# A change to a kernel

A Trainium2 kernel in raw Bass. Each change is traced through the code before it is run; then its result is given, and at the end why.

## The inputs

From the reference program:

~~~python
D_MODEL = 1024
BATCH = 1
SEQ = 512
DEPTH = 1
HEAD_DIM = 64
Q_BLOCK = 128
A_HEADS = 4
A_PATTERNS = ((128, 1), (512, 4), (2048, 16))
A_GROUPS = 3
A_WIDTH = A_HEADS * HEAD_DIM
B_HEADS = 4
B_WIDTH = B_HEADS * HEAD_DIM
IDX_HEADS = 4
IDX_DIM = 64
TOPK_MAX = 256
C_HEADS = 4
C_WIDTH = C_HEADS * HEAD_DIM
C_LORA_W = 32
C_LORA_A = 32
C_LORA_G = 64
C_LORA_V = 16
C_IN = 3 * C_WIDTH + C_LORA_W + C_LORA_A + C_LORA_G
C_GN_EPS = 64e-5
D_HEADS = 4
D_INNER = D_HEADS * HEAD_DIM
D_GROUPS = 2
D_STATE = 64
D_CONV = 4
D_CHUNK = 128
D_XBC = D_INNER + 2 * D_GROUPS * D_STATE
D_NORM_EPS = 1e-5
N_BRANCH = 4
BRANCH_WIDTH = 256
N_EXPERT_GROUPS = 4
EXPERTS_PER_GROUP = 8
N_EXPERTS = N_EXPERT_GROUPS * EXPERTS_PER_GROUP
TOP_K_EXPERTS = 2
D_EXPERT = 512
MOE_BLOCK = 128
LN_EPS = 1e-5
DEEPNORM_ALPHA = (2 * DEPTH) ** 0.25
DEEPNORM_BETA = (8 * DEPTH) ** -0.25
IN_WIDTH = sum(size for _, size in IN_SEGMENTS)
_first_inputs = first_inputs
_narrow_inputs = first_inputs
def setup_inputs(seed=0):
    out = dict(first_inputs(seed))
    for name, value in second_inputs(seed + 1).items():
        if name != "x":
            out[name + "_2"] = value
    return out
def setup_inputs(seed=0):
    import zlib
    import numpy as np
    out = dict(_drawn_inputs(seed))
    spreads = {}
    factors = {'ctx_2': 8.0,
     'c_ctx_2': 5.579,
     'b_ada_2': 8.0,
     'g_attn_2': 8.0,
     'w_in_2': 3.884,
     'g_qa_2': 8.0,
     'w_uq_2': 8.0,
     'g_kva_2': 8.0,
     'w_ukv_2': 6.491,
     'g_mla_q_2': 8.0,
     'g_mla_k_2': 8.0,
     'g_na_q_2': 8.0,
     'g_na_k_2': 8.0,
     'rpb_2': 8.0,
     'w_mla_o_2': 6.539,
     'w_na_o_2': 4.628,
     'w_out_2': 3.965,
     'g_mlp_2': 6.758}
    for name, (base, spread) in spreads.items():
        noise = np.random.default_rng([zlib.crc32(name.encode()), seed]).standard_normal(out[name].shape)
        drawn = base * np.exp(spread * noise) if base else spread * noise
        out[name] = jnp.asarray(drawn.astype(out[name].dtype))
    for name, factor in factors.items():
        out[name] = (out[name] * factor).astype(out[name].dtype)
    return out
~~~

## The kernel

This version passes the check below. Parts that the changes do not touch are left out, as marked.

~~~python
from contextlib import ExitStack
import concourse.bass as bass
from concourse import mybir
F32 = mybir.dt.float32
I32 = mybir.dt.int32
U32 = mybir.dt.uint32
ALU = mybir.AluOpType
ACT = mybir.ActivationFunctionType
AX = mybir.AxisListType.X
P = 128
BANK = 512
BANKS = 8
T = 512
TT = T // P
D = 1024
DK = D // P
HD = 64
# ... lines 18 to 23 left out
A_G, A_H = 3, 4
A_W = A_H * HD
OFF_A = 0
OFF_B = OFF_A + 3 * A_G * A_W
B_W = 256
OFF_IQ = OFF_B + 3 * B_W
OFF_IK = OFF_IQ + 256
OFF_IW = OFF_IK + 64
OFF_C = OFF_IW + 4
# ... lines 33 to 39 left out
WIDER = 28
# ... lines 41 to 44 left out
        self.nc, self.A, self.out, self.groups = nc, A, out, 0
# ... lines 46 to 51 left out
class Group:
    def __init__(self, pe, evac, on, tile=None, after=(), needs=(), other=None, pool="", reads=(), dma=False, into=None):
        self.dma, self.awaited, self.into, self.bank = dma, None, into, None
        self.pe, self.evac, self.on, self.tile, self.other = pe, evac, on, tile, other
        self.after, self.needs, self.pool, self.reads = tuple(after), tuple(needs), pool, tuple(reads)
class Entry:
    def __init__(self, head, parts, n, turns, masks=None):
        self.head, self.parts, self.n, self.turns, self.masks = head, parts, n, turns, masks
# ... lines 60 to 64 left out
class Signals:
# ... lines 66 to 72 left out
    def close(self):
        self.retired.extend(self._made.values())
        if len(self.retired) > 120:
            self._nc.clear_and_free_semaphores(list(self.retired))
# ... lines 77 to 80 left out
        self.eng, self.sem, self.n = eng, sem, 0
# ... lines 82 to 88 left out
class Stage:
    def __init__(self, nc, name):
        self.nc, self.name = nc, name
    def __enter__(self):
        self.ctx = ExitStack()
        self.sig = Signals(self.nc, self.name)
        return self
    def sb(self, name, shape, dt=F32):
        return self.ctx.enter_context(self.nc.sbuf_tensor(f"{self.name}_{name}", shape, dt))
    def __exit__(self, *e):
        if e[0] is None:
            self.sig.close()
        self.ctx.close()
class Weights:
    def __init__(self, nc, ring, tiles, slots, held, groups_done):
        self.bufs = [ring[:, i, :] for i in range(RING)]
        self.tiles, self.groups_done = tiles, groups_done
        self.slot, self.prior, self.turn = [], [], []
# ... lines 107 to 117 left out
        self.issued, self.taken = 0, 0
        self.last_group = {}
    def view(self, i):
        k, n = self.tiles[i][1:3]
        return self.bufs[self.slot[i]][:, 0:k * n].rearrange("p (k n) -> p k n", k=k)
    def load(self, sp):
        while self.issued < len(self.tiles):
# ... lines 125 to 129 left out
            src, view = self.tiles[i][0], self.view(i)
            src = src(sp) if callable(src) else src
# ... lines 132 to 135 left out
            for x, part in enumerate(parts):
                sp.dma_start(view[:, x * k:(x + 1) * k, :], part).then_inc(self.landed[self.slot[i]], 16)
            self.issued += 1
    def arrived(self, pe, i):
        pe.wait_ge(self.landed[self.slot[i]], 16 * self.turn[i])
def weight_tiles(w, c0, c1, width=BANK):
    k = w.shape[0] // P
    return [(w[:, c:min(c + width, c1)].rearrange("(k p) n -> p k n", p=P), k, min(width, c1 - c))
            for c in range(c0, c1, width)]
def group(pe, evac, on, tile=None, after=(), needs=(), other=None, pool="", reads=(), dma=False, into=None):
    return Group(pe, evac, on, tile, after, needs, other, pool, reads, dma, into)
def spread(groups, work):
    out, done = [], 0
    for i, g in enumerate(groups):
        out.append(g)
        upto = len(work) * (i + 1) // len(groups)
        out += work[done:upto]
        done = upto
    return out
ALL_BANKS = {"": [(b, 1) for b in range(BANKS)]}
LONG_BANKS = {"long": [(b, 1) for b in (6, 7)], "": [(b, 1) for b in range(6)]}
PAIRED_BANKS = {"scores": [(0, 2), (2, 2)], "": [(b, 1) for b in range(4, BANKS)]}
def products(M, name, groups, tiles=0, pools=ALL_BANKS, extra=None):
# ... lines 159 to 163 left out
    tally = {"v": 0, "s": 0, "g": 0}
    made = []
    for g in groups:
        if g.dma:
            g.landed = g.awaited or sig[f"landed{sum(x.dma for x in groups[:groups.index(g)])}"]
# ... lines 169 to 190 left out
        for on in "vsg":
# ... lines 192 to 197 left out
    def over(eng):
        for on in "vs":
            eng.wait_ge(moved[on], tally[on])
    with nc.Block() as block:
# ... lines 202 to 225 left out
        def mover(eng, on):
            link = Chain(eng, sig["chain_" + on])
            for g in groups:
# ... lines 229 to 233 left out
                if g.dma:
# ... lines 235 to 240 left out
            for g in groups:
                if g.dma and g.on == on and g.awaited is None:
# ... lines 243 to 251 left out
            if "scalar" in then:
                then["scalar"](act)
        @block.gpsimd
        def _(pool):
            if extra and "gpsimd" in extra:
                extra["gpsimd"](pool)
            if tally["g"]:
                mover(pool, "g")
            if "gpsimd" in then:
                then["gpsimd"](pool)
    sig.close()
def move(eng, out, in_, scale=None):
    if on_scalar(eng):
        return eng.activation(out, in_, ACT.Copy, scale=1.0 if scale is None else scale)
    if scale is None:
        return eng.tensor_copy(out, in_)
    return eng.tensor_scalar(out, in_, scale, None, ALU.mult)
def matmuls(pe, out, pairs):
    for j, (lhsT, rhs) in enumerate(pairs):
        last = pe.matmul(out, lhsT, rhs, start=(j == 0), stop=(j == len(pairs) - 1))
    return last
def column_groups(M, tile, c0, width, xT, out, on="v", scale=None, rows=T, evac=None, needs=()):
    w = M.weights.view(tile)
    k = w.shape[1]
    groups = []
    for r0 in range(0, rows, BANK):
        n = min(BANK, rows - r0)
        def pe(pe_, bank, r0=r0, n=n):
            return matmuls(pe_, bank[0:width, 0:n],
                           [(w[:, j, c0:c0 + width], xT[:, j, r0:r0 + n]) for j in range(k)])
        def ev(eng, bank, link, r0=r0, n=n):
            if evac:
                return evac(eng, bank[0:width, 0:n], link, r0, n)
            return move(eng, out[:, r0:r0 + n], bank[0:width, 0:n], scale)
        groups.append(group(pe, ev, on, tile, needs=needs))
    return groups
def four_columns(M, tile, c0, xT, parts, on="v"):
    w = M.weights.view(tile)
    def pe(pe_, bank):
        for k in range(DK):
            q = k % 4
            last = pe_.matmul(bank[32 * q:32 * q + 32, :], w[:, k, c0:c0 + 32], xT[:, k, :],
                              start=k < 4, stop=k >= 4)
        return last
    return group(pe, lambda eng, bank, link: move(eng, parts, bank), on, tile)
def picked_rows(M, parts, dst, of, on="v"):
    def pe(pe_, bank):
        for t in range(TT):
            last = pe_.matmul(bank[:, 4 * t:4 * t + 4], parts[:, t * P:(t + 1) * P], M.pick[:, :], start=True, stop=True)
        return last
    return group(pe, lambda eng, bank, link: move(eng, dst, bank[:, 0:4 * TT].rearrange("p (t n) -> p t n", t=TT)),
                 on, needs=(of,))
def picked_columns(M, parts, dst, of, on="v"):
    return group(lambda pe, bank: pe.matmul(bank[0:4, :], M.pick[:, :], parts, start=True, stop=True),
                 lambda eng, bank, link: move(eng, dst, bank[0:4, :]), on, needs=(of,))
def row_groups(M, tile, c0, width, xT, outs, on="vs", rows=T, evac=None, needs=()):
    w = M.weights.view(tile)
    k = w.shape[1]
    groups = []
    for t in range(rows // P):
        def pe(pe_, bank, t=t):
            return matmuls(pe_, bank[:, 0:width],
                           [(xT[:, j, t * P:(t + 1) * P], w[:, j, c0:c0 + width]) for j in range(k)])
        def ev(eng, bank, link, t=t):
# ... lines 316 to 320 left out
def transposes(M, src, dst, rows, cols, on="vs", evac=None, needs=None):
    groups = []
    for j in range(cols):
        for t0 in range(0, rows, 4):
# ... lines 325 to 336 left out
def attend(M, st, name, quads, heads, nk, chunks, bufs=None, pool="scores"):
# ... lines 338 to 342 left out
    scale = st.sb(f"{name}_scale", [P, 4, heads])
# ... lines 344 to 347 left out
    def score(i):
        entries = steps[i][2]
        def pe(pe_, bank):
            for j in range(len(entries[0].parts)):
                for e, entry in enumerate(entries):
                    c0, q, k, n = entry.parts[j]
                    last = pe_.matmul(bank[:, e * BANK + c0:e * BANK + c0 + n], q, k, start=True, stop=True)
            return last
        def mask(dve, bank, link):
# ... lines 357 to 419 left out
    def weigh(q):
        quad = quads[q]
        done = [g for i in range(N) if steps[i][0] == q for g in turned[i]]
        def pe(pe_, bank):
            first, count = set(), {}
# ... lines 425 to 456 left out
    link = Chain(pool, st.sig["made"])
# ... lines 458 to 460 left out
        link(pool.affine_select(out=ap, in_=ap, compare_op=op, fill=fill_value, base=0, pattern=pattern,
                                channel_multiplier=1))
# ... lines 463 to 471 left out
    nc, link = M.nc, Chain(pool, sig["windows"])
    def keep(ap, pattern, base, cm, fill_value):
        link(pool.affine_select(out=ap, in_=ap, compare_op=ALU.is_ge, fill=fill_value, base=base,
                                pattern=pattern, channel_multiplier=cm))
# ... lines 476 to 495 left out
def load_x(M, st):
    sig, ada = st.sig, M.ada
    x_rows = M.mixed[:, :, :, :].rearrange("p i k n -> p (i k n)").rearrange("p (t d) -> p t d", t=TT)
# ... lines 499 to 504 left out
        link = Chain(pool, sig["pick"])
# ... lines 506 to 511 left out
    gs = transposes(M, lambda t, j: x_rows[:, t, j * P:(j + 1) * P],
                    lambda j, t0, n: M.xT[:, j, t0 * P:(t0 + n) * P], TT, DK)
    first = gs[0].pe
    def first_pe(pe, bank):
        pe.wait_ge(sig["ident"], 1)
        pe.wait_ge(sig["x_in"], 16)
        return first(pe, bank)
    gs[0].pe = first_pe
    products(M, "xT", [group(None, ada.silu, "s")] + gs, extra={"sync": sync, "gpsimd": constants})
# ... lines 521 to 527 left out
def class_tokens(x, g, t):
    if g == 0:
        return x[:, t * P:(t + 1) * P]
# ... lines 531 to 540 stand in the diff
        def ev(eng, bank, link, r0, n, g=g, x=x, dst=dst, scale=scale):
            out = dst[:, x, :]
            if g:
# ... lines 544 to 552 stand in the diff
                for j in range(DK):
                    left = class_tokens(M.xT[:, j, :], g, t)
                    ends = dict(start=j == 0, stop=j == DK - 1)
                    if g < 2:
                        last = pe_.matmul(bank[:, 0:A_W], left, w[:, j, c0:c0 + A_W], **ends)
                        continue
                    for c in range(4):
# ... lines 560 to 567 stand in the diff
    for pair in range(2):
        for g, tiles in ((0, (0, 1)), (0, (2, 3)), (1, range(TT)), (2, range(TT))):
            blocks = [b for b in A_BLOCKS if b[0] == g and b[1] in tiles]
            c0 = blocks[0][2]
            heads = (2 * pair, 2 * pair + 1)
            def pe(pe_, bank, pair=pair, g=g, blocks=blocks, c0=c0):
                for _, t, c, n in blocks:
                    for e in range(2):
                        half = slice(e * HD, (e + 1) * HD)
                        k1 = (t + 1) * P
                        last = pe_.matmul(bank[:, e * BANK + c - c0:e * BANK + c - c0 + n],
                                          qT[half, 2 * g + pair, t * P:k1], kT[half, 2 * g + pair, k1 - n:k1],
                                          start=True, stop=True)
                return last
            def masked(dve, bank, link, g=g, tiles=tiles, blocks=blocks, c0=c0, heads=heads):
                m = (band, M.causal, block)[g]
                for e, h in enumerate(heads):
                    for _, t, c, n in blocks:
                        link.post(dve.tensor_tensor_reduce(
                            S[:, h, c:c + n], bank[:, e * BANK + c - c0:e * BANK + c - c0 + n],
                            m[:, m.shape[1] - n:m.shape[1]], 1.0, -3.0e38, ALU.add, ALU.max, top[:, g, t, h:h + 1]))
                dve.wait_ge(link.sem, link.n)
                some = slice(tiles[0], tiles[-1] + 1), slice(heads[0], heads[1] + 1)
                return dve.tensor_scalar(stats[:, g, some[0], some[1], 0], top[:, g, some[0], some[1]], -1.0, None,
# ... lines 592 to 599 left out
            scored = group(pe, masked, "v", pool="scores")
# ... lines 601 to 603 left out
def branch_a_mix(M, st, stats, factor, done):
# ... lines 605 to 609 left out
    def to_natural(x, d):
        return d.rearrange("(i t) c -> i t c", t=TT), x
    def classes(d, q):
# ... lines 613 to 619 stand in the diff
                       stats[:, 1, :, :, :].rearrange("p t h n -> p t (h n)"), done))
    for q in range(4):
        out[1].append(send(classes(dram[1], q),
# ... lines 623 to 658 left out
def branch_a_out(M, st, S, v, factor, ready, oT):
    PT = st.sb("PT", [P, 2, A_COLS])
    gs, weighed = [], []
    scales, turns = [], []
    for h in range(A_H):
        def scale(dve, _, link, h=h):
            s = S[:, h, :]
            dve.tensor_scalar(s[:, 0:P], s[:, 0:P], factor[:, 0, 0, h:h + 1], None, ALU.mult)
            for g, c0, n, t0 in ((0, P, 2 * P, 1), (1, 7 * P, P, 0), (2, 11 * P, P, 0)):
                x = s[:, c0:c0 + (TT - t0) * n].rearrange("p (t n) -> p t n", n=n)
# ... lines 669 to 671 left out
        scales.append(group(None, scale, "v", after=ready))
    order = [0, 1, 2, 3, 4, 5, 6] + list(range(7, 15))
    for h in range(A_H):
        pair, side = h // 2, h % 2
        mine = []
        for a, b in ((0, 4), (4, 7), (7, 11), (11, 15)):
# ... lines 678 to 682 left out
            mine.append(group(pe, lambda eng, bank, link, side=side, a=a, b=b: move(
                eng, PT[:, side, a * P:b * P], bank[:, 0:(b - a) * P]), "sv"[a % 2], needs=(scales[h],),
# ... lines 685 to 688 left out
        def weigh(pe, bank, pair=pair):
# ... lines 690 to 695 left out
            for g, c0 in ((1, 7 * P), (2, 11 * P)):
                for t in range(TT):
                    for x in range(2):
                        h, half = 2 * pair + x, slice(x * HD, (x + 1) * HD)
                        right = PT[:, x, c0 + t * P:c0 + (t + 1) * P]
# ... lines 701 to 704 left out
                                         start=False, stop=g == 2 and t == TT - 1)
            return last
        weighed.append(group(weigh, lambda eng, bank, link, pair=pair: move(eng, oT[:, pair, :], bank), "v",
# ... lines 708 to 752 stand in the diff
            for _ in range(TOPK // 8):
                link(dve.max(top[:, :], s))
# ... lines 755 to 762 stand in the diff
        qk = st.sb("qk", [P, 2, 6, T])
# ... lines 764 to 770 stand in the diff
            band = sa.sb("band", [P, 2 * P])
            block = sa.sb("block", [P, P])
            stats = sa.sb("stats", [P, A_G, TT, A_H, 2])
            factor = sa.sb("factor", [P, A_G, TT, A_H])
            small = sa.sb("small", [WIN, 3, 2 * WIN])
            def masks_and_zeros(pool):
                link = Chain(pool, sa.sig["masks"])
# ... lines 778 to 788 left out
                link(pool.memset(z, 0.0))
                spare = M.y_slot.rearrange("(p n) d -> n p d", n=NBLK)
                for b in range(BLOCKS, NBLK):
# ... lines 792 to 810 stand in the diff
                steps = []
                for t in (t0, t0 + 1):
                    n, entries = (t + 1) * P, []
                    for h in (2 * pair, 2 * pair + 1):
                        half = slice((h % 2) * HD, (h % 2 + 1) * HD)
                        entries.append(Entry(h, [(0, b_qT[half, pair, t * P:n], b_kT[half, pair, 0:n], n)], n,
                                             [(s * P, P, 0, s) for s in range(t + 1)], [(0, n, mask[:, t, 0:n])]))
                        entries[-1].half = t - t0
                    steps.append(entries)
                weigh = [(side, b_v[:, s, (2 * pair + side) * HD:(2 * pair + side + 1) * HD], s, 0, P,
                          P if s > t0 else 0, 2 * P) for s in range(t0 + 2) for side in range(2)]
# ... lines 822 to 828 stand in the diff
    return bass.AP(dram.tensor, dram.offset, [[0, P], [1, n]])
def rwkv_masks(M, st, full, corner, upper, upper_eq, level, eye, reset, heads, pair):
    def masks(pool):
        link = Chain(pool, st.sig["masks"])
# ... lines 833 to 835 left out
        def both(dst, m):
            for p0 in (0, CH):
                link(pool.tensor_copy(dst[p0:p0 + CH, :], m[p0:p0 + CH, p0:p0 + CH]))
        both(eye, M.ident)
# ... lines 840 to 845 left out
        both(corner, upper)
        for i in range(6):
# ... lines 848 to 853 left out
            both(level[:, i, :], full)
# ... lines 855 to 860 left out
def gate_and_out(M, t0, n, xT, oT, merged, sg, tmp, used, halves, gate_fn=None):
    out = []
    width = sg.shape[2]
    for half in range(2):
        wg, wb = M.weights.view(t0 + 2 * half), M.weights.view(t0 + 1)
        for t in range(TT):
            rows = slice(t * P, (t + 1) * P)
            for c in range(0, BANK, width):
                cols = slice(half * BANK + c, half * BANK + c + width)
                slot = len(used) % sg.shape[1]
                s, x = sg[:, slot, :], tmp[:, slot, :]
# ... lines 872 to 879 left out
                def add(dve, bank, link, s=s, x=x, t=t, cols=cols):
                    m = merged[:, t, cols]
                    if halves:
                        link(dve.scalar_tensor_tensor(x, s, 1.0, bank[:, 0:width], ALU.add, ALU.mult))
                        return dve.scalar_tensor_tensor(m, x, 0.5, m, ALU.mult, ALU.add)
                    if n == 0:
                        return dve.tensor_tensor(m, s, bank[:, 0:width], ALU.mult)
                    link(dve.tensor_tensor(x, s, bank[:, 0:width], ALU.mult))
                    return dve.tensor_tensor(m, m, x, ALU.add)
# ... lines 889 to 894 left out
def woven(steps, work):
    out, done = [], 0
    for i, step in enumerate(steps):
# ... lines 898 to 903 left out
def branches(M, oT, merged):
    nc, A = M.nc, M.A
    with Stage(nc, "c_first") as sf:
# ... lines 907 to 919 left out
        pc = big[:, 0:7 * (T + 1)].rearrange("p (c n) -> p c n", c=7)
        def small(sp):
            s = sf.sig["small"]
            for j, n in enumerate(("c_w0", "c_a0", "c_kk", "c_ka", "c_rk")):
# ... lines 924 to 926 left out
            sp.dma_start(lora[32:64, :], A["c_a2"][0]).then_inc(s, 16)
            sp.dma_start(lora[64:P, :], A["c_g2"][0]).then_inc(s, 16)
            sp.wait_ge(s, 9 * 16)
# ... lines 930 to 937 stand in the diff
            work = st.sb("work", [P, 4096 + 2048 + 8192])
            gates = [work[:, 4096 + i * D:4096 + (i + 1) * D].rearrange("p (s n) -> p s n", s=4) for i in range(2)]
            ssm = Ssm(M, st, big, work)
            branch_c(M, st, oT, big, work, pc, level, corner, upper, upper_eq, eye, heads, pair, reset, cols, mu,
                     lora,                    merged, gates, ssm)
            branch_d(M, st, oT, merged, gates, ssm)
def branch_c(M, st, oT, big, work, pc, level, corner, upper, upper_eq, eye, heads, pair, reset, cols, mu, lora,
             merged, gates, ssm):
    A, sig, W = M.A, st.sig, M.weights
# ... lines 947 to 954 left out
    mix, b_hat, k_hat, rk, decay = part(z, 7), *(part(z + 3584 + i * 1024, 2) for i in range(4))
    inv_T, inv, xT, xz = (squares(z + i * 2048) for i in range(4))
# ... lines 957 to 973 left out
    operands, ready = rwkv_operands(M, pc, mu, mix, steps, cols, lora, heads, pair, reset, r_hat, a_hat, b_hat, k_hat,
                                    rk, decay, ends, g_rows, bonus)
    v = mix[:, 4:6, :]
    rows = []
    for src, dst in ((b_hat, b_rows), (k_hat, k_rows), (v, v_rows)):
        rows += transposes(M, lambda c, t, src=src: src[:, c, t * P:(t + 1) * P],
                           lambda t, c0, n, dst=dst: dst[:, t, :], 2, TT, on="s", needs=[ready] * 2)
    outer = []
    for par in range(2):
        def pe_corners(pe, bank, par=par):
            h0 = par * HD
            for x in range(8):
                for c in range(2):
                    at = slice((2 * (x // 2) + c) * CH, (2 * (x // 2) + c + 1) * CH)
# ... lines 988 to 990 left out
        outer.append(group(pe_corners, lambda eng, bank, link, par=par: eng.tensor_tensor(
            MT[:, par, :, :, :].rearrange("p t h n -> p (t h) n"), bank.rearrange("p (x n) -> p x n", n=CH),
            corner[:, :].unsqueeze(1).to_broadcast([P, 8, CH]), ALU.mult), "v", needs=ready, after=ready))
    for dst, left, right, mask in ((NT, k_hat, a_hat, upper),
                                   (RBT, b_hat, r_hat, upper_eq), (RKT, k_hat, r_hat, upper_eq)):
        for par in range(2):
            for t2 in range(0, TT, 2):
                def pe_(pe, bank, left=left, right=right, par=par, t2=t2):
                    for x in range(4):
                        t, hh = t2 + x // 2, x % 2
                        h0, at = par * HD, slice(t * P, (t + 1) * P)
# ... lines 1002 to 1010 left out
    made = tuple(rows + outer)
# ... lines 1012 to 1017 left out
    t0 = W.taken
# ... lines 1019 to 1023 left out
    gs = woven(operands, fill[:a]) + woven([rows[i:i + 2] for i in range(0, 12, 2)] + [outer], []) \
        + woven(inverse, fill[a:b]) + woven(scan, fill[b:] + late[:2]) + woven(output, late[2:]) + turned
    products(M, "c_p", gs, tiles=12, extra={"sync": loads, "gpsimd": ssm.constants, "late": ssm.landed})
def rwkv_operands(M, pc, mu, mix, steps, cols, lora, heads, pair, reset, r_hat, a_hat, b_hat, k_hat, rk, decay, ends,
# ... lines 1028 to 1037 left out
    mixed = [group(None, lambda dve, _, link, c=c: shift(dve, link, c), "v") for c in range(7)]
# ... lines 1039 to 1054 left out
        def pe_gates(pe, bank, i=i):
# ... lines 1056 to 1060 left out
        gated.append(group(pe_gates, lambda act, bank, link, i=i: act.activation(
            g_rows[:, 2 * i:2 * i + 2, :].rearrange("p t n -> p (t n)"), bank, ACT.Copy), "s", needs=(lows,)))
# ... lines 1063 to 1109 left out
        last = dve.tensor_tensor(b_hat[:, :, :], a[:, :, :], grow[:, :, :], ALU.mult)
# ... lines 1111 to 1116 left out
def rwkv_inverse(M, MT, level, eye, inv, inv_T, xT, xz, made):
# ... lines 1118 to 1124 left out
    def product(q, left, right, ev, on, needs, after=()):
        def pe_(pe, bank):
            for x in range(8):
                for p0 in (0, CH):
                    at = slice(p0, p0 + CH)
# ... lines 1130 to 1134 left out
    def add(buf, q):
        return lambda dve, bank: dve.tensor_tensor(eight(buf, q), bank, eight(buf, q), ALU.add)
    halves = [masked(0, q, made) for q in range(2)]
    eyes = [group(None, lambda dve, _, link, q=q: dve.tensor_copy(eight(inv, q), eyes_), "v", after=made) for q in range(2)]
    first = [group(None, lambda dve, _, link, q=q: dve.tensor_tensor(eight(inv_T, q), eight(xT, q), eyes_, ALU.add), "v",
                   after=(halves[q],)) for q in range(2)]
# ... lines 1141 to 1174 left out
        def pe_u0(pe, bank, t=t, pb=pb, now=now, mine=mine):
# ... lines 1176 to 1180 left out
        first = group(pe_u0, lambda dve, bank, link, t=t, pb=pb: dve.tensor_copy(
            u0[pb:pb + CH, t, :], bank[pb:pb + CH, 0:C_W]), "v", needs=states + (made if c == 0 else ()))
        def pe_u(pe, bank, t=t, pb=pb):
# ... lines 1184 to 1189 left out
        def pe_y(pe, bank, t=t, pb=pb, now=now, mine=mine):
# ... lines 1191 to 1202 left out
        def fade(dve, _, link, par=par, c=c):
# ... lines 1204 to 1212 left out
        def pe_state(pe, bank, t=t, pb=pb):
# ... lines 1214 to 1220 left out
        def advance(dve, bank, link, par=par, c=c):
# ... lines 1222 to 1238 left out
    half = 2 * C_W
# ... lines 1240 to 1244 left out
        yi, q, at = yh[:, 8 * i:8 * i + 8, :], sq.rearrange("p (h n) -> p h n", n=HD), slice(8 * i, 8 * i + 8)
# ... lines 1246 to 1255 left out
        after=(counted[i],)) for i in range(2)]
    def finish(dve, link, i):
        yi, at, rows = yh[:, 8 * i:8 * i + 8, :], slice(8 * i, 8 * i + 8), slice(2 * i, 2 * i + 2)
# ... lines 1259 to 1273 left out
        self.M, self.sig = M, st.sig
# ... lines 1275 to 1294 left out
        self.mask = st.sb("mask", [P, P])
# ... lines 1296 to 1309 left out
        link = Chain(pool, self.sig["ssm_masks"])
        link(pool.memset(self.mask[:, :], 1.0))
        link(pool.affine_select(out=self.mask[:, :], in_=self.mask[:, :], compare_op=ALU.is_ge, fill=0.0,
                                base=0, pattern=[[1, P]], channel_multiplier=-1))
        link(pool.memset(self.eps[:, :], 1e-5))
    def projections(self, t0, free):
        M = self.M
        gs = row_groups(M, t0, 0, 256, M.xT, None, on="s", evac=lambda eng, bank, link, t:
                        eng.activation(self.silu_z[:, t, :], bank, ACT.Silu))
        for c in range(4):
            gs += column_groups(M, t0 + 3 * (c // 2), (256 + c * P) % BANK, P, M.xT, self.pre[:, c, :], "v")
        parts = four_columns(M, t0 + 3, 256, M.xT, self.dt_parts)
# ... lines 1322 to 1326 left out
    t0 = M.weights.taken
    fill = gate_and_out(M, t0, 2, M.xT, oT[2], merged, gates[0], gates[1], [], True)
    conv, made, spread_ = mamba_conv(M, ssm)
# ... lines 1330 to 1340 left out
    gs = woven(conv + [rows + [flipped]], fill[:7]) + woven(ssd, fill[7:14]) + woven(output, fill[14:]) + turned
# ... lines 1342 to 1355 left out
        return act.activation(e, e, ACT.Exp, scale=-1.0)
# ... lines 1357 to 1428 left out
        def weigh(dve, bank, link, h=h, s=s, i=i, n=n):
# ... lines 1430 to 1457 left out
def merge_groups(M, tile_of, xT, oT, merged, sg, tmp, tiles, needs=(), free=()):
    parts, used = [], []
    for n in range(len(oT)):
        for half in range(2):
# ... lines 1462 to 1485 left out
def merged_parts(M, t0, xT, oT, merged, S, made, R, p1, sg, tmp, begun=0):
    free, used, blocks = (), [[], []], []
    for n in range(begun, len(oT)):
        at = t0 + 3 * (n - begun)
        wb = M.weights.view(at + 2)
        parts, ends, free = seven(M, at, at + 1, row_quarters(xT), S, made, R, p1,
                                  lambda x, i, j: sg[:, x, 2 * i + j, :], after=used, free=free)
        used = [[], []]
        def gated(t, half, n=n, wb=wb, ends=ends, at=at):
# ... lines 1495 to 1520 left out
        made = row_sums(row_quarters(xT), S)
# ... lines 1522 to 1524 left out
def half_transposes(M, src, dst, r, on="vs", needs=(), after=(), evac=None):
    gs = []
    for j in range(0, DK, 2):
        def pe(pe_, bank, j=j):
# ... lines 1529 to 1930 left out
BLOCKS = PAIRS + QUADS
# ... lines 1932 to 2213 left out
    def add(dve, link, t):
        dve.wait_ge(sig[f"y{t}"], 32)
        for c in range(2):
            link(dve.scalar_tensor_tensor(x[:, t, :], yg[:, c, t, :], route.gate[:, c, t:t + 1],
                                          x[:, t, :], ALU.mult, ALU.add))
        link.post(dve.bn_stats(stats[:, t, 0, :], x[:, t, 0:BANK]))
        link(dve.bn_stats(stats[:, t, 1, :], x[:, t, BANK:D]))
        return dve.bn_aggr(mv[:, t, :], stats[:, t, :, :])
# ... lines 2222 to 2241 left out
CTX = 256
TC = CTX // P
TA = (T + CTX) // P
MH, QK, NOPE, ROPE = 8, 96, 64, 32
# ... lines 2246 to 2248 left out
OFF_NA = OFF_CKV + KV_LORA + ROPE
NA_W = 512
# ... lines 2251 to 2352 left out
class Ada:
    RUN = 10
    AT = 2 * RUN
# ... lines 2356 to 2415 left out
def with_ada(M, gs, t0, n, on="v", whole=False):
    out, late, sums, old = [], [], [], []
    if whole:
        sums, picked = M.ada.run(M, [t0 + 3 * j + 1 + x for j in range(n) for x in range(2)], (), on, "ada")
    for j in range(n):
        mine = [g for g in gs if g.tile == t0 + 3 * j]
        out += mine[:1] + late + mine[1:]
        if whole:
            out += sums[2 * j:2 * j + 2]
            late = [picked] if j == n - 1 else []
            continue
        pair, turn = M.ada.run(M, [t0 + 3 * j + 1, t0 + 3 * j + 2], old[-2:-1], on)
        old.append(turn)
        out += pair
        late = [turn]
    return out + late
# ... lines 2432 to 3011 left out
        def add(n, x, left, right, needs, then=None, after=()):
            v = V[n, x]
            def ev(eng, bank, link, k=k):
                if k == 0:
                    return move(eng, v, bank)
                total = eng.tensor_tensor(v, v, bank, ALU.add)
                if then is None:
                    return total
                link(total)
                return then(eng, link, x)
            now[n, x] = product(k, x, left, right, ev, "s" if k == 0 else "v", needs,
                                (before[n, x],) + tuple(after) if k else (), n in ("1", "2"))
            return now[n, x]
# ... lines 3025 to 3212 left out
def context_sections(M, st, tile):
# ... lines 3214 to 3317 left out
    low_work, ups, keys, kT, v = latent_rows(0, tile(3))
# ... lines 3319 to 3330 left out
    qT = low[0:QK, 0:2048].rearrange("p (h n) -> p h n", h=MH)
    q_turned = head_transposes(M, q, qT, TC, QK ** -0.5, q_made)
    mixed = attention("mla_c", lambda h, t: (qT[:, h, t * P:(t + 1) * P], kT[:, h, :]), v, y[0], 1536)
# ... lines 3334 to 3337 left out
    ks, vs = (row_groups(M, tile(7 + i), 0, NA_W, hT, lambda t, b=b: b[:, t, :], rows=CTX)
# ... lines 3339 to 3356 left out
    for n in range(2):
        first, second = parts[4 * n:4 * n + 2], parts[4 * n + 2:4 * n + 4]
# ... lines 3359 to 3403 left out
def late_context(M, st):
# ... lines 3405 to 3417 left out
    def column(eng, bank, dst, i):
# ... lines 3419 to 3433 left out
    ks, vs = (row_groups(M, t0 + 1 + 2 * i, 0, NA_W, hT, lambda t, b=b: b[:, t, :], on="s", rows=CTX)
# ... lines 3435 to 3440 left out
def late_keys(M, st, early, late):
    A = M.A
    kT, nkT = early[0:QK, 0:MH * CTX].rearrange("p (h n) -> p h n", h=MH), early[:, MH * CTX:MH * CTX + 4 * CTX]
# ... lines 3444 to 3458 left out
    k_turned = head_transposes(M, rows, kT, TC, made=k_made)
    for b in k_turned:
        b.on = "s"
    saves = [group(None, lambda act, _, link, dst=dst, src=src: act.dma_start(dst, src), "s", after=of, dma=True)
             for dst, src, of in ((M.ctx_k[1], early[0:QK, 0:MH * CTX], k_turned), (M.ctx_nk[1], nkT, nk_turned))]
    return loads, k_work + nk_work + k_turned + nk_turned, k_turned + nk_turned, saves
def by_slot(sections, places, slots):
    out = [[] for _ in range(slots)]
    for i, section in enumerate(sections):
        end = places[i + 1] if i + 1 < len(places) else slots - 1
        held = max([j for j, g in enumerate(section) if g.tile is not None], default=-1) + 1
# ... lines 3470 to 3474 left out
def second_block(M):
    nc, A = M.nc, M.A
    with Stage(nc, "layers") as st:
        layers = [Layer(M.mod[l]) for l in range(LAYERS)]
        for l, L in enumerate(layers):
# ... lines 3480 to 3485 left out
        for l, L in enumerate(layers):
            with Stage(nc, f"mix{l}") as sm:
# ... lines 3488 to 3491 left out
def program(nc, A, out):
    M = Machine(nc, A, out)
    with ExitStack() as ctx:
        def sb(name, shape, dt=F32):
            return ctx.enter_context(nc.sbuf_tensor(name, shape, dt))
# ... lines 3497 to 3504 stand in the diff
        tiles = []
        for j, t in enumerate(branch):
            tiles += [t] + turns[2 * j:2 * j + 2]
        gates = [weight_tiles(w_in, OFF_GATES + n * D, OFF_GATES + (n + 1) * D) for n in range(4)]
        outs = [weight_tiles(A["w_branch"][0, n], 0, D, D) for n in range(4)]
# ... lines 3510 to 3516 left out
        tiles += weight_tiles(A["w_out"][0], 0, D)
# ... lines 3518 to 3550 left out
        M.weights = Weights(nc, ring, tiles, slots, held, nc.alloc_semaphore(name="groups_done"))
        M.scratch_L = nc.dram_tensor("scratch_L", [4, T], F32).ap()
        M.x_stored = nc.alloc_semaphore(name="x_stored")
        M.x_landed = [nc.alloc_semaphore(name=f"x_landed{t}") for t in range(TT)]
# ... lines 3555 to 3625 left out
~~~

## The check

Each version is built for the chip and then run in the instruction-level simulator with its race detector on. The run must end, and the outputs must be finite and agree with the reference within bounds. A version can fail by a data race, a semaphore race, a deadlock, NaN or inf, wrong values, a read of memory that it has not written, or a refusal by the build. The simulator fills memory that was never written with NaN and refuses most reads of bytes that still belong to an earlier tile. The race detector takes semaphore waits and drains, with what follows from them, as order. Queue order serves between TensorE's matmuls and transposes, except in the row-tile case below; on another engine it does not order a compute instruction's write after an earlier compute instruction's read, whatever the distance. It also counts as data races, when nothing orders them, two engines on one PSUM bank and 32-partition quadrant, reads included; two matmuls from different row tiles of one tiling mode into one bank and quadrant; and two Pool instructions in which different Q7 cores both read or both write the same 16 partitions, the cores being counted from each operand's start partition. A wait on an engine's compute instruction covers its earlier compute instructions. Most reads of SBUF or PSUM bytes last written under another tensor's name are refused, padding included.

## Change 1, to the kernel above

~~~diff
--- before.py
+++ after.py
@@ -531,10 +531,10 @@
     if g == 1:
         return x.rearrange("p (i c) -> p c i", c=4)[:, t, :]
     return x.rearrange("p (i c) -> p c i", c=16)[:, 4 * t:4 * t + 4, :]
-def branch_a_in(M, qT, kT, v, extra):
-    t0 = M.weights.taken
+def branch_a_in(M, qT, kT, index_in, logits, choices, extra):
+    t0 = M.weights.taken + 3
     nq = A_G * A_W
-    gs = []
+    columns = []
     for lo in range(0, 2 * nq, P):
         g, x = (lo % nq) // A_W, (lo % nq) // P
         dst, scale = (qT, HD ** -0.5) if lo < nq else (kT, None)
@@ -544,9 +544,19 @@
                 c = 4 if g == 1 else 16
                 out, bank = class_order(out, g), bank.rearrange("p (i c) -> p i c", c=c)
             return move(eng, out, bank, scale)
-        gs += column_groups(M, t0 + 3 * (lo // BANK), lo % BANK, P, M.xT, None, "vs"[(lo // P) % 2], evac=ev)
+        columns += column_groups(M, t0 + 3 * (lo // BANK), lo % BANK, P, M.xT, None, "s", evac=ev)
+    gs = with_ada(M, list(index_in) + columns, t0 - 3, 4, "s", whole=True)
+    for i, column in enumerate(columns[:6]):
+        at = gs.index(column) + 1
+        gs[at:at] = logits[4 * i:4 * i + 4]
+    at = gs.index(columns[5]) + 5
+    gs[at:at] = choices
+    products(M, "a_in", gs, tiles=12, pools=ADA_BANKS, extra=extra)
+def branch_a_values(M, v):
+    t0 = M.weights.taken
+    gs = []
     for g in range(A_G):
-        tile, c0 = t0 + 9 + 3 * (g // 2), (g % 2) * A_W
+        tile, c0 = t0 + 3 * (g // 2), (g % 2) * A_W
         w = M.weights.view(tile)
         for t in range(TT):
             def pe(pe_, bank, g=g, t=t, w=w, c0=c0):
@@ -560,8 +570,8 @@
                         last = pe_.matmul(bank[32 * c:32 * c + 32, 0:A_W], left[:, c, :], w[:, j, c0:c0 + A_W], **ends)
                 return last
             gs.append(group(pe, lambda eng, bank, link, g=g, t=t: move(
-                eng, v[:, t, g * A_W:(g + 1) * A_W], bank[:, 0:A_W]), "vs"[t % 2], tile))
-    products(M, "a_in", with_ada(M, gs, t0, 5, whole=True), tiles=15, pools=ADA_BANKS, extra=extra)
+                eng, v[:, t, g * A_W:(g + 1) * A_W], bank[:, 0:A_W]), "s", tile))
+    return with_ada(M, gs, t0, 2)
 def branch_a_scores(M, st, qT, kT, S, band, block, stats):
     top = st.sb("top", [P, A_G, TT, A_H])
     gs, done = [], []
@@ -613,7 +623,7 @@
         return d.rearrange("(i t q) c -> q i t c", t=TT, q=4)[q]
     gs, out, in_ = [], [[], []], []
     def send(dst, src, after):
-        g = group(None, lambda eng, _, link: eng.dma_start(dst, src), "s", after=after, dma=True)
+        g = group(None, lambda eng, _, link: eng.dma_start(dst, src), "g", after=after, dma=True)
         gs.append(g)
         return g
     out[0].append(send(dram[0].rearrange("(i t) c -> i t c", t=TT),
@@ -708,45 +718,50 @@
                              needs=turns[h - 1] + turns[h]))
         gs += [scales[h - 1], scales[h], *turns[h - 1], *turns[h], weighed[-1]]
     return gs
-def branch_b_in(M, qT, kT, v, iqT, ikT, iw, iw_parts):
-    t0 = M.weights.taken
+def branch_b_in(M, qT, kT, v):
+    t0 = M.weights.taken + 6
     gs = []
     for c in range(4):
         gs += column_groups(M, t0, c * P, P, M.xT, (qT if c < 2 else kT)[:, c % 2, :], "vs"[c % 2],
                             HD ** -0.5 if c < 2 else None)
     gs += row_groups(M, t0 + 3, 0, B_W, M.xT, lambda t: v[:, t, :])
+    return with_ada(M, gs, t0, 2)
+def branch_b_index_in(M, iqT, ikT, iw, iw_parts):
+    t0 = M.weights.taken
+    gs = []
     for c in range(2):
-        gs += column_groups(M, t0 + 3, B_W + c * P, P, M.xT, iqT[:, c, :], "vs"[c])
-    w = M.weights.view(t0 + 6)
+        gs += column_groups(M, t0, c * P, P, M.xT, iqT[:, c, :], "vs"[c])
+    w = M.weights.view(t0)
     def both(pe, bank):
         for j in range(DK):
             for half in (0, HD):
-                last = pe.matmul(bank[half:half + HD, :], w[:, j, 0:HD], M.xT[:, j, :], start=j == 0, stop=j == DK - 1)
+                last = pe.matmul(bank[half:half + HD, :], w[:, j, B_W:B_W + HD], M.xT[:, j, :], start=j == 0,
+                                 stop=j == DK - 1)
         return last
-    gs.append(group(both, lambda eng, bank, link: move(eng, ikT, bank), "s", t0 + 6))
-    parts = four_columns(M, t0 + 6, HD, M.xT, iw_parts)
+    gs.append(group(both, lambda eng, bank, link: move(eng, ikT, bank), "s", t0))
+    parts = four_columns(M, t0, B_W + HD, M.xT, iw_parts, "s")
     gs.append(parts)
-    return with_ada(M, gs, t0, 3) + [picked_rows(M, iw_parts, iw, parts)]
-def branch_b_index(M, st, iqT, ikT, iw, mask):
-    relu = st.sb("relu", [P, 4, 9 * P])
-    top = st.sb("top", [P, 8])
+    return gs + [picked_rows(M, iw_parts, iw, parts)]
+def branch_b_index(M, st, iqT, ikT, iw, mask, relu):
+    top = st.sb("top8", [P, 8])
     first = group(None, lambda dve, _, link: dve.tensor_copy(mask[:, 0, 0:P], M.causal[:, :]), "v")
-    logits, works = [], [first]
+    logits, choices, added = [], [], []
     for t in range(1, TT):
-        n, r0 = (t + 1) * P, (0, 0, 2, 5)[t] * P
-        adds = []
+        n = (t + 1) * P
         for h in range(4):
+            slot = relu[:, len(added) % 2, 0:n]
             def pe(pe_, bank, t=t, h=h, n=n):
                 half = slice((h % 2) * HD, (h % 2 + 1) * HD)
                 return pe_.matmul(bank[:, 0:n], iqT[half, h // 2, t * P:n], ikT[half, 0:n], start=True, stop=True)
-            logits.append(group(pe, lambda act, bank, link, h=h, n=n, r0=r0: act.activation(
-                relu[:, h, r0:r0 + n], bank[:, 0:n], ACT.Relu, scale=HD ** -0.5), "s"))
-            def add(dve, _, link, t=t, h=h, n=n, r0=r0):
-                s, r = mask[:, t, 0:n], relu[:, h, r0:r0 + n]
+            rectified = group(pe, lambda act, bank, link, n=n, slot=slot: act.activation(
+                slot, bank[:, 0:n], ACT.Relu, scale=HD ** -0.5), "s", after=added[-2:-1])
+            def add(dve, _, link, t=t, h=h, n=n, slot=slot):
+                s = mask[:, t, 0:n]
                 if h == 0:
-                    return dve.tensor_scalar(s, r, iw[:, t, h:h + 1], None, ALU.mult)
-                return dve.scalar_tensor_tensor(s, r, iw[:, t, h:h + 1], s, ALU.mult, ALU.add)
-            adds.append(group(None, add, "v", after=(logits[-1], *adds)))
+                    return dve.tensor_scalar(s, slot, iw[:, t, h:h + 1], None, ALU.mult)
+                return dve.scalar_tensor_tensor(s, slot, iw[:, t, h:h + 1], s, ALU.mult, ALU.add)
+            added.append(group(None, add, "v", after=(rectified, *added[-1:])))
+            logits.append([rectified, added[-1]])
         def choose(dve, _, link, t=t, n=n):
             s, diag = mask[:, t, 0:n], mask[:, t, n - P:n]
             link(dve.tensor_tensor(diag, diag, M.causal[:, :], ALU.add))
@@ -755,8 +770,8 @@
                 link(dve.match_replace(s, top[:, :], s, -3.0e38))
             link(dve.tensor_scalar(s, s, -2.0e38, NEG, ALU.is_ge, ALU.mult))
             return dve.tensor_tensor(diag, diag, M.causal[:, :], ALU.add)
-        works += adds + [group(None, choose, "v", after=(adds[-1],))]
-    return logits + works
+        choices.append(group(None, choose, "v", after=(added[-1],)))
+    return sum(logits, []), [first, *choices]
 def branches_ab(M, oT_a, oT_b, big, c_in, c_extra):
     nc = M.nc
     with Stage(nc, "ab") as st:
@@ -764,7 +779,8 @@
         qT, kT = qk[:, 0, :, :], qk[:, 1, :, :]
         b_qT, b_kT = qT[:, 0:2, :], qT[:, 2:4, :]
         b_v = qT[:, 4:6, :].rearrange("p a n -> p (a n)").rearrange("p (t n) -> p t n", t=TT)
-        iqT, ikT, iw = kT[:, 0:2, :], kT[:, 2, :], kT[:, 3, 0:4 * TT].rearrange("p (t n) -> p t n", t=TT)
+        iqT, ikT = kT[:, 0:2, :], kT[:, 2, :]
+        mask = M.mixed[:, 2:4, :, :].rearrange("p i k n -> p (i k) n")
         S = big[:, 0:A_H * A_COLS].rearrange("p (h n) -> p h n", h=A_H)
         with Stage(nc, "a") as sa:
             v = sa.sb("v", [P, TT, A_G * A_W])
@@ -792,19 +808,18 @@
                     pool.dma_start(spare[b], z).then_inc(sa.sig["zeroed"], 16)
                 window_mask(M, small, sa.sig, pool)
                 pool.wait_ge(sa.sig["zeroed"], SPARE * 16)
-            branch_a_in(M, qT, kT, v, {"gpsimd": masks_and_zeros})
+            iw = sa.sb("iw", [P, TT, 4])
+            index_in = branch_b_index_in(M, iqT, ikT, iw, kT[:, 3, :])
+            logits, choices = branch_b_index(M, sa, iqT, ikT, iw, mask, oT_b)
+            branch_a_in(M, qT, kT, index_in, logits, choices, {"gpsimd": masks_and_zeros})
             scores, done = branch_a_scores(M, sa, qT, kT, S, band, block, stats)
             mix, ready = branch_a_mix(M, sa, stats, factor, done)
-            b_in = branch_b_in(M, b_qT, b_kT, b_v, iqT, ikT, iw, kT[:, 4, :])
+            values = branch_a_values(M, v)
+            b_in = branch_b_in(M, b_qT, b_kT, b_v)
             out = branch_a_out(M, sa, S, v, factor, ready, oT_a)
-            n = len(b_in) - 6
-            sends, rest = mix[:7], mix[7:]
-            products(M, "ab", scores + b_in[:6] + sends + b_in[6:10] + rest + b_in[10:n] + out[:2] + b_in[n:] + out[2:],
-                     tiles=9, pools=PAIRED_BANKS)
-        mask = st.sb("mask", [P, TT, T])
-        with Stage(nc, "b_index") as si:
-            index = branch_b_index(M, si, iqT, ikT, iw, mask)
-            products(M, "b_index", index[:12] + c_in() + index[12:], tiles=6, pools=ADA_BANKS, extra=c_extra)
+            scales, out = [g for g in out if not g.pe], [g for g in out if g.pe]
+            products(M, "ab", spread(scores, values) + b_in[:2] + mix + b_in[2:5] + scales + b_in[5:9] + out[:8]
+                     + b_in[9:11] + out[8:17] + b_in[11:] + out[17:], tiles=12, pools=PAIRED_BANKS)
         quads = []
         for pair in range(2):
             for t0 in range(0, TT, 2):
@@ -822,7 +837,8 @@
                 quads.append(Quad(steps, weigh, lambda eng, bank, link, pair=pair, t0=t0: move(
                     eng, oT_b[:, pair, t0 * P:(t0 + 2) * P], bank), 2 * P))
         with Stage(nc, "b_att") as sb:
-            products(M, "b_att", sum(attend(M, sb, "b", quads, 2, T, TT), []), pools=PAIRED_BANKS)
+            products(M, "b_att", spread(sum(attend(M, sb, "b", quads, 2, T, TT), []), c_in()), tiles=6,
+                     pools=PAIRED_BANKS, extra=c_extra)
 CH = 64
 NCH = T // CH
 def row_bcast(dram, n):
@@ -930,8 +946,8 @@
         def c_in():
             t0, gs = M.weights.taken, []
             for c in range(7):
-                gs += column_groups(M, t0 + 3 * (c // 4), (c % 4) * P, P, M.xT, pc[:, c, 1:T + 1], "s")
-            return with_ada(M, gs, t0, 2, "s", whole=True)
+                gs += column_groups(M, t0 + 3 * (c // 4), (c % 4) * P, P, M.xT, pc[:, c, 1:T + 1], "vs"[c % 2])
+            return with_ada(M, gs, t0, 2, "v")
         masks = rwkv_masks(M, sf, full, corner, upper, upper_eq, level, eye, reset, heads, pair)
         branches_ab(M, oT[0], oT[1], big, c_in, {"sync": small, "gpsimd": masks})
         with Stage(nc, "cd") as st:
@@ -3497,8 +3513,9 @@
         M.ps = ctx.enter_context(nc.psum_tensor("ps", [P, BANKS, BANK], F32))
         ring = sb("ring", [P, RING, TILE])
         w_in = A["w_in"][0]
-        branch = weight_tiles(w_in, 0, OFF_B)
-        branch += weight_tiles(w_in, OFF_B, OFF_C + WIDER)
+        branch = weight_tiles(w_in, OFF_IQ, OFF_C + WIDER)
+        branch += weight_tiles(w_in, 0, OFF_B)
+        branch += weight_tiles(w_in, OFF_B, OFF_IQ)
         branch += weight_tiles(w_in, OFF_C, OFF_DZ)
         branch += weight_tiles(w_in, OFF_DZ, OFF_GATES + WIDER)
         turns = weight_tiles(A["w_ada_2"][0], 0, 6 * D) + weight_tiles(A["w_ada_2"][1], 0, 6 * D)
~~~

### Trace

1. Hunks in order.
 - `branch_a_in`: takes `index_in, logits, choices`; q/k columns move to "s"; the list is built by `with_ada(..., t0 - 3, 4, "s", whole=True)`, then logits and choices are inserted; 12 tiles, `ADA_BANKS`.
 - `branch_a_values`: the v projection becomes a separate list on "s".
 - `send`: the DMA moves from "s" to "g".
 - `branch_b_in` is split; `branch_b_index_in` takes the index projections into `iqT`, `ikT`, `iw_parts`, `iw`.
 - `branch_b_index`: `relu` becomes two slots of `oT_b`; the list is split into logits and choices.
 - `branches_ab`: `iqT = kT[:, 0:2]`, `ikT = kT[:, 2]`, parts in `kT[:, 3]`, `iw` a fresh tensor of stage "a", `mask` in `M.mixed[:, 2:4]`; "ab" is re-ordered with 12 tiles; `b_att` takes `c_in`.
 - `c_in`: "vs", not whole.
 - `program`: the order of the weight tiles changes.

2. Do the tile numbers still match? `weight_tiles(w_in, OFF_IQ, OFF_C + WIDER)` is 256 + 64 + 4 + 28 = 352 columns, one tile. 0 to 2304 gives five tiles, OFF_B to OFF_IQ is 768 columns and gives two. With two Ada tiles after each: index at 0, A at 3, 6, 9, 12, 15, B at 18, 21, C from 24. `a_in` takes 0..11: index at `t0 - 3 = 0`, columns at 3, 6, 9 for `lo` up to 1408. "ab" takes 12..23: values at 12 and 15 (g = 2 uses columns 0:256 of the 256-wide tile), B at `taken + 6 = 18` and 21. `b_att` takes 24..29. 12 + 12 + 6 = 30, as 15 + 9 + 6 before. The index offsets `B_W` = 256 and `B_W + HD` = 320, width 32, end at 352. The numbers close. The slot table is left out.

3. Is each group of `index_in` still in the issued list? `branch_b_index_in` returns `gs + [picked_rows(M, iw_parts, iw, parts)]`. The first four groups (two columns, `both`, `parts`) carry tile 0. `picked_rows` ends `on, needs=(of,))`, so its tile is None. The list goes through `with_ada`, which keeps only `mine = [g for g in gs if g.tile == t0 + 3 * j]` for j = 0..3, that is tiles 0, 3, 6, 9, and returns `out + late`. None equals none of these. The group is dropped. The old code appended it after `with_ada(M, gs, t0, 3)`; that append is gone.

4. What follows for `iw`? `iw = sa.sb("iw", [P, TT, 4])` is a new tensor, and its only printed writer is the dropped group. The first add runs `dve.tensor_scalar(s, slot, iw[:, t, h:h + 1], None, ALU.mult)` with t = 1, h = 0. It reads bytes nobody wrote under that name. This is a fault on every schedule: NaN, or a refused read.

5. What orders the logits' reads of `iqT` and `ikT`? The logit is `group(pe, ..., "s", after=added[-2:-1])`, with `needs=()` and `reads=()`. `picked_rows`, a PE step that reads an evacuated result, names it in `needs` with `needs=(of,)`. For the first logit `added` is empty, so `after` is empty too. Before the change the index projections ran in the "ab" block and the logits in the "b_index" block, so the block's end stood between them. Now both are in `a_in`, and that separation is gone.

6. Can the order come from somewhere else? The issued list begins: iq column 0 (evacuated on VectorE), iq column 1 (ScalarE), `both` (ScalarE), `parts` (ScalarE), two Ada sums, column 0, then logit (t = 1, h = 0). This logit reads `iqT[0:64, 0, 128:256]`, written by VectorE out of the first group's bank, and `ikT[0:64, 0:256]`, written by ScalarE out of the third.
 Here only a PE wait that covers those moves would order it. A bank's reuse could give one. The sums are passed the pool name "ada", so if they use it, the default-pool groups before the logit are five, and the logit is the sixth. To wait on the third group's move it would have to find a default pool of at most three banks. `ADA_BANKS` is left out, so the exact size cannot be read; no explicit dependency is printed. The weight wait `pe.wait_ge(self.landed[...])` covers a DMA only. The Trainium skill's architecture page says that engines are independent and meet only through semaphores, so queue positions on VectorE and PE give nothing. The suspicion holds: the logit's matmul and the writes of `iqT` and `ikT` have no printed order.

7. Are the later overwrites of `iqT` ordered? Columns 6 and up write `kT[:, 0]` onward. The 24 logit and add groups go in four at a time behind columns 0..5, so the last logit precedes column 6. Column 6 moves on ScalarE after the last rectification, which follows its matmul; the later PE result is waited on as well. This side closes.

8. Relu slots: add k reads slot k % 2; rectification k carries `after=added[-2:-1]`, which is add k - 2. For k = 2 that is add 0, the last reader of slot 0. For k = 11 it is add 9, slot 1. This closes. `after=(rectified, *added[-1:])` orders each add behind the previous one.

9. Choices: `at = gs.index(columns[5]) + 5` lies behind the last four inserted groups. `first` writes the t = 0 mask only. Each `choose` follows the latest add of its t. This closes.

10. "ab": values are moved on "s" before the transposed turns on "s", which the weighing names in `needs=turns[h - 1] + turns[h]`; those moves come later on the same queue, and a wait on an engine's compute instruction covers its earlier compute instructions. `out` without scales has 8 + 1 + 8 + 1 = 18 groups, and the slices [:8], [8:17], [17:] take all. `b_in` has 14 groups and its slices cover all of them. `send` on "g" is a plain copy from GpSimd, which the skill's DMA page allows. These close as far as printed.

11. `c_in` in `b_att`: the tiles are 24 and 27, `pc` is not read by the attention in the printed lines, and "vs" only divides the moves. Nothing is found here.

12. Weighing. Two faults stand. The unwritten `iw` is certain by the printed lines, and it is met at the first add on VectorE. The missing order between the index moves and the first logit's matmul is met earlier: that matmul precedes its rectification, which precedes the add. Only an unusually small hidden bank pool would cover it. With the race detector on, the first thing met should be a data race on `qk` (the `iqT` and `ikT` slices). If it is somehow covered, the forecast falls to the read of unwritten `iw`, as a refusal or NaN.

Verdict before the run: it fails with a data race (chance of passing: 3 in 100).

### Result

The version read memory that it had not written, or went out of bounds.

~~~text
RuntimeError: Attempt to read data for sbuf tensor a_iw (id: 47) accessed memory that's uninitialized
~~~

## Trying a fix

Steps 3 and 4 found this: `a_iw` is the `sb("iw", ...)` of stage "a", and its writer `picked_rows` is lost in `with_ada`. The group must be issued, with `iw` as a view, since a move takes no bare tensor; one `needs` orders the first add behind it and closes step 5.

~~~diff
--- before.py
+++ after.py
@@ -547,4 +547,7 @@
         columns += column_groups(M, t0 + 3 * (lo // BANK), lo % BANK, P, M.xT, None, "s", evac=ev)
     gs = with_ada(M, list(index_in) + columns, t0 - 3, 4, "s", whole=True)
+    at = gs.index(index_in[-2]) + 1
+    gs[at:at] = index_in[-1:]
+    logits[0].needs = tuple(index_in)
     for i, column in enumerate(columns[:6]):
         at = gs.index(column) + 1
@@ -809,5 +812,5 @@
                 window_mask(M, small, sa.sig, pool)
                 pool.wait_ge(sa.sig["zeroed"], SPARE * 16)
-            iw = sa.sb("iw", [P, TT, 4])
+            iw = sa.sb("iw", [P, TT, 4])[:, :, :]
             index_in = branch_b_index_in(M, iqT, ikT, iw, kT[:, 3, :])
             logits, choices = branch_b_index(M, sa, iqT, ikT, iw, mask, oT_b)
~~~

The picked group follows `parts`, so `iw` is written, through a view that the move accepts. The first logit's matmul waits for all five index moves; its rectification and the first add follow it, which orders `iqT`, `ikT` and `iw`. No cycle arises, because the five stand earlier in the list. One more default bank turn is used. The remaining risk is a hidden fault in the re-ordered "ab" block or its Ada turns, whose helper is left out. Chance of passing: 77 in 100.

The patched version deadlocked.

~~~text
DeadlockException: Deadlock detected!
simulate(): machine quiescent with 14 timeline(s) still parked — deadlock:
  The program has branches, so an instruction said to be still to come may never run.
  Core 0: DVE is stuck at I-1621 (EventSemaphore, just before kernel.py:643): ab_landed5 (Sem142) is 0 and must be >= 16. Nothing found on this core adds to it under that name.
  Core 0: ACT is stuck at I-1815 (Activation, kernel.py:649): ab_moved_v (Sem134) is 11 and must be >= 
~~~

### A second try, on top of the first

The run shows the first fault gone: `a_iw` is no longer named, and block "ab", after "a_in", now stops on one that it hid. VectorE waits for 16 on `ab_landed5`, and nothing found adds to it; ScalarE's wait on `ab_moved_v`, at 11 (its bound is cut), likely follows from VectorE's. The change moved every `send` of `branch_a_mix` from "s" to "g". GpSimd issues them only inside `mover(pool, "g")`, guarded by `if tally["g"]`. A group that moves a result increments `moved[on]`, while a transfer increments its own `landed`, so the tally likely leaves transfers out. Block "ab" has no other printed "g" group, so the tally is likely 0 and the mover is never emitted. The guard must ask for any group on "g"; that keeps the transfers on GpSimd, where the change put them.

~~~diff
--- before.py
+++ after.py
@@ -256,5 +256,5 @@
             if extra and "gpsimd" in extra:
                 extra["gpsimd"](pool)
-            if tally["g"]:
+            if any(g.on == "g" for g in groups):
                 mover(pool, "g")
             if "gpsimd" in then:
~~~

With the guard true, GpSimd runs the mover and issues every transfer of "ab" in list order, so `ab_landed5` should reach 16 and VectorE goes on. Blocks without a "g" group emit what they did. The risks are that the left-out lines of `mover` treat a transfer on GpSimd otherwise than on ScalarE, and that a race in the re-ordered "ab", or in "b_att" with `c_in`, shows only now. Chance of passing: 66 in 100.

The patched version passed the check.

The run confirms that the two patches together pass; the patched version was not run on a chip. The second patch alters what is emitted only in a block that has a "g" group while `tally["g"]` is 0. The deadlock and then the pass therefore show that the guard was false in "ab". How the left-out lines count the tally is not shown; that transfers are left out of it remains the likely reading. No run tests the first try's claim that a move takes no bare tensor. The patches cure both faults and keep the transfers on GpSimd. `tuple(index_in)` makes the first logit's matmul wait for the move of `iw` too, which only the adds read, so that one wait is wider than the matmul needs.

## Why change 1 failed

Two rules decide the case. The first is in the code and the first message: a group that `with_ada` filters out is not issued unless it is put back into the list, and the simulator refuses most reads of bytes that nobody wrote, this add's read of `iw` among them. Before the change the picking group was appended behind `with_ada`, out of the filter's reach, and the end of a block stood between the index projections and the logits.

The second shows in the deadlock: a wait for a transfer passes only if some engine issues that transfer. On GpSimd the groups of a block are issued only where the guard of `mover` holds. Before the change `send` put its transfers on "s", so this guard did not concern them. The pass after an edit of that guard alone bears this out, though how the tally treats transfers is not printed.

A result on a chip would be wrong too, with the first fault alone: the code would weight the index logits with whatever bytes lay in `iw`. That was not run.

The trace in hindsight. Steps 3 and 4 reached the first cause. Step 12 went wrong: it ranked the missing order between the index moves and the first logit above the unwritten `iw`, because that matmul comes earlier. It held that only "an unusually small hidden bank pool" could cover the pair, although step 6 had found that `ADA_BANKS` is left out and its size cannot be read. Lines of `products` and of `M.ada.run` that could hold another wait are left out too, so "only" was not supported. Step 4 had found the read of `iw` unwritten on every schedule, and that was enough to put it first.

The result does not show whether the race was real. Either a wait that is not printed ordered the pair or the refused read was reported first. The printed dependency is missing all the same, and the patched version supplies it with `logits[0].needs = tuple(index_in)`.

Step 10 passed the second fault. It asked whether a plain copy may be issued from GpSimd, which it may, and not whether this block issues one there. The printed line `if tally["g"]:` was the place to stop: with the tally's code left out, "These close as far as printed" should have been an open question.

To carry over. When a list of groups is newly routed through a helper that selects by tile, check each group against the selector, above all those built without a tile, and find who still writes their outputs. When groups move to another engine, check the guard under which that engine issues anything. Rank a read left unwritten on every schedule above a race that hangs on a bank count not in view.
